# A change to a kernel

A Trainium2 kernel in raw Bass for eight cores. Each change is traced through the code before it is run; then its result is given, and at the end why.

## The inputs

From the reference program:

~~~python
D_MODEL = 1024
BATCH = 4
SEQ = 8192
DEPTH = 1
GLA_HEADS = 4
GLA_DV = D_MODEL // GLA_HEADS
GLA_DK = GLA_DV // 2
GLA_RANK = 16
GLA_TAU = 16.0
GLA_CHUNK = 64
SWA_HD = 64
SWA_HEADS = D_MODEL // SWA_HD
SWA_KV_HEADS = 2
SWA_WINDOW = 128
ROPE_DIM = SWA_HD // 4
ROPE_THETA = 500000.0
D_FF = 2816
CONV_W = 3
N_BRANCH = 2
LN_EPS = 1e-5
RMS_EPS = 1e-6
ALPHA = (2.0 * DEPTH) ** 0.25
BETA = (8.0 * DEPTH) ** -0.25
N_MOD = 6
SPLITS = (
    GLA_HEADS * GLA_DK,
    GLA_HEADS * GLA_DK,
    GLA_HEADS * GLA_DV,
    GLA_HEADS * GLA_DV,
    GLA_RANK,
    SWA_HEADS * SWA_HD,
    SWA_KV_HEADS * SWA_HD,
    SWA_KV_HEADS * SWA_HD,
    N_BRANCH * D_MODEL,
)
D_IN = sum(SPLITS)
SPLIT_POINTS = tuple(int(v) for v in np.cumsum(SPLITS)[:-1])
def setup_inputs(seed: int = 0) -> dict:
    key = jax.random.key(seed)
    ks = jax.random.split(key, 20)
    f32 = jnp.float32
    L, D = DEPTH, D_MODEL
    nrm = lambda k, shape, s: jax.random.normal(k, shape, f32) * s
    return {
        "x": nrm(ks[0], (BATCH, SEQ, D), 1.0),
        "c": nrm(ks[1], (BATCH, D), 1.0),
        "positions": jnp.broadcast_to(jnp.arange(SEQ, dtype=jnp.int32), (BATCH, SEQ)),
        "w_ada": nrm(ks[2], (L, D, N_MOD * D), 0.5 * D ** -0.5),
        "b_ada": nrm(ks[3], (L, N_MOD * D), 0.01),
        "w_in": nrm(ks[4], (L, D, D_IN), D ** -0.5),
        "gla_w_lr": nrm(ks[5], (L, GLA_RANK, GLA_HEADS * GLA_DK), GLA_RANK ** -0.5),
        "gla_b_lr": nrm(ks[6], (L, GLA_HEADS * GLA_DK), 0.01),
        "gla_norm_g": 1.0 + nrm(ks[7], (L, GLA_DV), 0.01),
        "swa_sinks": nrm(ks[8], (L, SWA_HEADS), 1.0),
        "w_o": nrm(ks[9], (L, D, D), BETA * D ** -0.5),
        "ln1_g": 1.0 + nrm(ks[10], (L, D), 0.01),
        "ln1_b": nrm(ks[11], (L, D), 0.01),
        "w_up": nrm(ks[12], (L, D, 2 * D_FF), D ** -0.5),
        "conv_w": nrm(ks[13], (L, CONV_W, 2 * D_FF), CONV_W ** -0.5),
        "conv_b": nrm(ks[14], (L, 2 * D_FF), 0.01),
        "w_down": nrm(ks[15], (L, D_FF, D), BETA * D_FF ** -0.5),
        "ln2_g": 1.0 + nrm(ks[16], (L, D), 0.01),
        "ln2_b": nrm(ks[17], (L, D), 0.01),
    }
~~~

## The kernel

This version passes the check below. Parts that the changes do not touch are left out, as marked.

~~~python
import numpy as np
from contextlib import ExitStack
import concourse.bass as bass
import concourse.mybir as mybir
from concourse.bass_utils import run_bass_kernel_spmd
F32 = mybir.dt.float32
BF16 = mybir.dt.bfloat16
I32 = mybir.dt.int32
AF = mybir.ActivationFunctionType
ALU = mybir.AluOpType
D = 1024
KC = 8
DFF = 2816
NUP = 44
# ... lines 15 to 22 left out
NPRE = 31
NSUB = 33
NTILE = 8
GROUPS = [list(range(i, min(i + 4, NPRE))) for i in range(0, NPRE, 4)]
NG = len(GROUPS)
# ... lines 28 to 30 left out
class Sig:
    def __init__(self, nc, st, name):
        self.sem = st.enter_context(nc.semaphore(name))
        self.n = 0
        self.value = {}
    def up(self, *event):
        self.n += 1
        self.value[event] = self.n
        return 1
    def landed(self, *event):
        self.n += 16
        self.value[event] = self.n
        return 16
    def of(self, *event):
        return self.value[event] if self.counted else 1
# ... lines 46 to 51 left out
class Region:
    def __init__(self, nc, start, end):
        self.nc, self.at, self.end = nc, start, end
    def put(self, name, shape, dt=F32):
        size = int(np.prod(shape[1:])) * (2 if dt == BF16 else 4)
        start = self.at
# ... lines 58 to 64 stand in the diff
        if g == NG:
# ... lines 66 to 91 stand in the diff
        runs = {"s": s, "t": s - 1, "w": s - 2, "n": s + 1}
        out += [(name, runs[run], a) for name, run, a in step if 0 <= runs[run] < NSUB]
    return out
PE_STEP = [("lra", "s", 0), ("kv", "s", 0), ("sc", "t", 0), ("wo", "w", 0), ("wo", "w", 1), ("sc", "t", 1), ("v", "s", 0), ("kqT", "t", 0), ("z", "s", 0),
# ... lines 96 to 98 left out
ACT_STEP = [("lra", "s", 0), ("kv", "s", 0), ("sc", "t", 0), ("v", "s", 0), ("sc", "t", 1), ("kqT", "t", 0), ("z", "s", 0), ("v", "s", 1), ("ln1", "w", 0),
            ("sc", "t", 2), ("qb", "s", 0), ("qb", "s", 1), ("D", "s", 0), ("sc", "t", 3), ("o", "t", 0), ("ln", "n", 0), ("r", "s", 0), ("r", "s", 1),
            ("swaT", "s", 0), ("ga", "s", 0), ("ga", "s", 1), ("xT", "n", 0), ("gb", "s", 0), ("gb", "s", 1), ("y", "t", 0)]
DVE_STEP = [("sc", "t", 0), ("kv", "s", 0), ("wo", "w", 0), ("wo", "w", 1), ("sc", "t", 1), ("ln1", "w", 0), ("A", "t", 0), ("z", "s", 0), ("U", "t", 0),
# ... lines 103 to 122 stand in the diff
def build():
    nc = bass.Bass("TRN2", target_bir_lowering=False)
    def din(name, shape, dt=F32):
        return nc.dram_tensor(name, list(shape), dt, kind="ExternalInput").ap()
    def dscr(name, shape, dt=BF16):
        return nc.dram_tensor(name, list(shape), dt, kind="Internal").ap()
# ... lines 129 to 140 left out
    ln_rows_d = din("ln_rows", [4, D])
# ... lines 142 to 154 left out
    with st:
        def sig(name):
            return Sig(nc, st, name)
# ... lines 158 to 164 left out
        w_o = wreg.put("w_o_sb", [128, KC, D], BF16)
# ... lines 166 to 168 left out
        c_start = ident_at - 11040
# ... lines 170 to 186 left out
        kT = creg.put("kT", [128, 2, 128], BF16)
# ... lines 188 to 191 left out
        mv = creg.put("mv", [128, 8, 2])
        rn = creg.put("rn", [128, 8, 3])
# ... lines 194 to 205 left out
        eps_ln, eps_rms, one_col, mhalf = small[:, 0:1], small[:, 1:2], small[:, 2:3], small[:, 3:4]
# ... lines 207 to 212 left out
        qtm = r2.put("qtm", [128, 16, 64], BF16)
# ... lines 214 to 218 left out
        ln_bc = r2.put("ln_bc", [128, 2, D])
        P = r2.put("P", [128, 16, 128], BF16)
        T = r2.put("T", [128, 4, 256], BF16)
# ... lines 222 to 228 left out
        kqT = r2.put("kqT", [128, 8, 128], BF16)
        sil = r2.put("sil", [128, D], BF16)
        RA = r2.put("RA", [128, D], BF16)
        SB = r2.put("SB", [128, D], BF16)
        qT = r2.put("qT", [128, 8, 128], BF16)
        U = r2.put("U", [128, 4, 256])
# ... lines 235 to 239 left out
        ktm = r2.put("ktm", [128, 128], BF16)
        ybf = Region(nc, p2_at, early_end).put("ybf", [128, D], BF16)
        yT = Region(nc, kqT_at, c_start).put("yT", [128, KC, 128], BF16)
        gate1 = Region(nc, gate1_at, c_start).put("gate1", [128, D])
        stage = [ya, tb]
# ... lines 245 to 253 left out
        hp_at = r1.at
# ... lines 255 to 257 left out
        G = r1.put("G", [128, 4, D])
        r1 = Region(nc, hTp_at, c_start)
# ... lines 260 to 267 stand in the diff
        posi = al.put("posi", [128, NSUB + 1], I32)
# ... lines 269 to 287 left out
        acc = [r3.put("acc%d" % i, [128, 512]) for i in range(5)]
# ... lines 289 to 293 left out
        edge = r3.put("edge", [128, NUP, 2])
# ... lines 295 to 300 left out
        w_col = {("k", 0): 272, ("q", 0): 784, ("v", 0): 1296, ("v", 1): 1808, ("qb", 0): 2320, ("qb", 1): 2832, ("r", 0): 3344, ("r", 1): 3856,
                 ("ga", 0): 4368, ("ga", 1): 4880, ("gb", 0): 5392, ("gb", 1): 5904}
# ... lines 303 to 311 stand in the diff
        ln3s = [k for k in norms3 if k[0] == "ln"]
# ... lines 313 to 319 left out
        aidx = {key: i for i, key in enumerate(acc_uses)}
        d_cst, d_cb, d_flag, d_ccol, d_wlr, d_gn, d_sink, d_pos, d_sc1, d_sh1, d_bcol, d_lnbc, d_gate1, d_wsm, d_c3, d_mod3, d_cast_up, d_cast_down = (
# ... lines 322 to 328 left out
        d_stage = [sig("d_stage%d" % i) for i in range(2)]
# ... lines 330 to 334 left out
        p_pre, p_mix, p_ffn = sig("p_pre"), sig("p_mix"), sig("p_ffn")
        a_silc, a_trig, a_xn, a_hTp, a_lraP, a_z, a_w, a_kTM, a_GT, a_U, a_hT, a_lra, a_v, a_kv, a_qtm, a_kqT, a_P, a_es, a_E, a_e, a_sq, \
            a_rms, a_qT, a_kT, a_sil, a_RA, a_SB, a_yT, a_h2T, a_halo, a_acc, a_gelu, a_norm = (
            sig("a_" + n) for n in ("silc", "trig", "xn", "hTp", "lraP", "z", "w", "kTM", "GT", "U", "hT", "lra", "v", "kv", "qtm", "kqT", "P",
                "es", "E", "e", "sq", "rms", "qT", "kT", "sil", "RA", "SB", "yT", "h2T", "halo", "acc", "gelu", "norm"))
        v_c, v_sc, v_ang, v_row, v_one, v_stat, v_hTp, v_ls, v_scan, v_tot, v_kout, v_s0, v_G, v_Gb, v_GT, v_hT, v_ropek, v_ropeq, v_cp, v_m, v_AT, v_U, \
# ... lines 341 to 348 stand in the diff
        sigs += list(d_w.values())
# ... lines 350 to 360 left out
        def sync_program(sy):
            def const(s, dst, src):
                sy.dma_start(out=dst, in_=src).then_inc(s.sem, s.landed())
            def load_x(m):
                src = x_main[m * 128:(m + 1) * 128, :] if m >= 0 else x_pre[(m + NPRE) * 128:(m + NPRE + 1) * 128, :]
                if m >= 4:
                    sy.wait_ge(d_xo[xslot(m - 4)].sem, d_xo[xslot(m - 4)].of(m - 4))
                elif m - 4 >= -NPRE:
                    sy.wait_ge(a_xn.sem, a_xn.of(m - 4))
                sy.dma_start(out=xr[xslot(m)][:, :], in_=src).then_inc(d_x[xslot(m)].sem, d_x[xslot(m)].landed(m))
            def load_rowb(i):
                v, hh = ADA[i]
                sy.dma_start(out=rowb[i % 2][:, :], in_=b_ada_d[:, v * D + hh * 512:v * D + hh * 512 + 512]).then_inc(
                    d_rowb[i % 2].sem, d_rowb[i % 2].landed(i))
            def row(i):
                v, hh = ADA[i]
                sy.wait_ge(v_row.sem, v_row.of(i))
                sy.dma_start(out=s_rows[v:v + 1, hh * 512:hh * 512 + 512], in_=rowb[i % 2][:, :]).then_inc(
                    d_rowo[i % 2].sem, d_rowo[i % 2].landed(i))
                if i + 2 < 12:
                    sy.wait_ge(d_rowo[i % 2].sem, d_rowo[i % 2].of(i))
                    load_rowb(i + 2)
# ... lines 383 to 405 left out
            sy.wait_ge(p_mix.sem, p_mix.of("kv", -1))
            for i in range(2):
                sy.wait_ge(d_rowo[i].sem, d_rowo[i].of(10 + i))
            const(d_sc1, sc1row[:, :], s_rows[1:2, :].partition_broadcast(128))
            const(d_sh1, sh1row[:, :], s_rows[0:1, :].partition_broadcast(128))
# ... lines 411 to 422 stand in the diff
            for s in range(NSUB + 2):
                if s == NSUB:
                    sy.wait_ge(d_cast_up.sem, d_cast_up.of(7))
                    for j in range(11):
                        key = up_key[j]
                        sy.wait_ge(p_mix.sem, p_mix.of(key[0], NSUB - 1, key[1]))
                        sy.dma_start(out=w_up[j][:, :, :], in_=s_up.rearrange("(k p) c -> p k c", p=128)[:, :, j * 512:(j + 1) * 512]).then_inc(
                            d_wup[j].sem, d_wup[j].landed())
# ... lines 431 to 437 left out
            def load_xa(i, s):
                k = lidx3[("ln", i, s)]
                if k >= 2:
                    sy.wait_ge(a_xn.sem, a_xn.of(*ln3s[k - 2][1:]))
                r0 = 128 + i * 512 + s * 128 if i >= 0 else 0
                sy.wait_ge(d_xo[xslot(r0 // 128)].sem, d_xo[xslot(r0 // 128)].of(r0 // 128))
                sy.dma_start(out=xas[k % 2][:, :], in_=s_x1[r0:r0 + 128, :]).then_inc(d_xa[k % 2].sem, d_xa[k % 2].landed(i, s))
            def load_xb(i, s):
                k = 4 * i + s
                if k >= 2:
                    u = k - 2
                    sy.wait_ge(d_out[k % 2].sem, d_out[k % 2].of(u // 4, u % 4))
                r0 = 128 + k * 128
                sy.dma_start(out=xbs[k % 2][:, :], in_=s_x1[r0:r0 + 128, :]).then_inc(d_xb[k % 2].sem, d_xb[k % 2].landed(i, s))
# ... lines 452 to 481 left out
        def tensor_program(te):
            rings = {"a": (0, 1, 2, 3), "k": (4, 5, 6, 7), "proj": (0, 1, 2), "att": (3, 4, 5, 6, 7), "up": (0, 1, 2, 3), "down": (4, 5), "xt": (6, 7)}
            turn, freed = {}, {}
            def take(ring, use, s, *event):
                i = turn.get(ring, 0)
                turn[ring] = i + 1
                b = rings[ring][i % len(rings[ring])]
                if b in freed:
                    s0, event0 = freed[b]
                    te.wait_ge(s0.sem, s0.of(*event0))
                freed[b] = (s, event)
                bank_of[use] = b
                return banks[b]
            def done(m, s, *event):
                m.then_inc(s.sem, s.up(*event))
            def row(i):
                bk = take("a", ("row", i), v_row, i)
                te.wait_ge(d_w[slab_key[i]].sem, d_w[slab_key[i]].of("ada", i))
                for kc in range(KC):
                    m = te.matmul(bk[0:1, :], lhsT=sc_bf[:, kc:kc + 1], rhs=w512[slab_key[i]][:, kc, :], start=(kc == 0), stop=(kc == KC - 1))
                done(m, p_pre, "row", i)
# ... lines 503 to 530 left out
            def pre_k(g, h):
# ... lines 532 to 538 left out
            def pre_kT(g, i):
                subs = range(2 * i, min(2 * i + 2, len(GROUPS[g])))
                bkb = take("a", ("pkT", g, i), a_kTM, g, i)[:, :].bitcast(BF16)
                te.wait_ge(v_kout.sem, v_kout.of(g, 3))
# ... lines 543 to 546 left out
            def pre_G(g, i):
                h, half = i // 2, i % 2
# ... lines 549 to 555 left out
            def kvlast(g, a):
                bk = take("a", ("kv", -1), v_ropek, -1)
                for kc in range(KC):
# ... lines 559 to 571 stand in the diff
                    te.wait_ge(d_w[("v", h // 2)].sem, d_w[("v", h // 2)].of())
# ... lines 573 to 576 left out
            def mod(g, a):
# ... lines 578 to 583 left out
                                          start=(kc == 0), stop=(kc == KC - 1))
# ... lines 585 to 604 stand in the diff
                    m = te.matmul(bk[:, 0:rhs.shape[2]], lhsT=hTs[s % 2][:, kc, :], rhs=rhs[:, kc, :], start=(kc == 0), stop=(kc == KC - 1))
                done(m, p_mix, *use)
            def have_w(s, key):
                if s == 0:
                    te.wait_ge(d_w[key].sem, d_w[key].of())
            def lra(s, a):
                bk = take("proj", ("lra", s), a_lra, s)
                te.wait_ge(a_hT.sem, a_hT.of(s))
                te.wait_ge(v_hT.sem, v_hT.of(s))
# ... lines 614 to 616 left out
            def kv(s, a):
                proj(("kv", s), s, w_sm[:, :, 16:272], v_ropek, s)
            def z(s, a):
                bk = take("proj", ("z", s), v_ls, s)
# ... lines 621 to 626 stand in the diff
                proj(("qb", s, j), s, w512[("qb", j)], v_ropeq, s, j)
# ... lines 628 to 635 left out
            def ga(s, j):
                have_w(s, ("ga", j))
                proj(("ga", s, j), s, w512[("ga", j)], a_RA, s, j)
            def gb(s, j):
                have_w(s, ("gb", j))
                proj(("gb", s, j), s, w512[("gb", j)], a_SB, s, j)
            def D_(s, a):
# ... lines 643 to 649 left out
            def kqT_(t, a):
# ... lines 651 to 710 left out
            def swaT(s, a):
                if s >= 0:
                    bkb = take("att", ("qT", s), a_qT, s)[:, :].bitcast(BF16)
                    te.wait_ge(g_qtm.sem, g_qtm.of(s))
# ... lines 715 to 719 left out
                te.wait_ge(g_ktm.sem, g_ktm.of(s))
                done(te.transpose(bkb[:, 0:128], ktm[:, :], ident_bf[:, :]), p_mix, "kT", s)
            def y(t, a):
                bkb = take("att", ("y", t), a_yT, t)[:, :].bitcast(BF16)
                te.wait_ge(g_y.sem, g_y.of(t))
# ... lines 725 to 727 left out
            def wo(t, j):
                bk = take("att", ("wo", t, j), v_x, t, j)
                te.wait_ge(a_yT.sem, a_yT.of(t))
                if t == 0 and j == 0:
                    te.wait_ge(g_wo.sem, g_wo.of(KC - 1))
# ... lines 733 to 742 stand in the diff
                bkb = take("xt", ("xT3", i, s), *((a_h2T, i, s) if s % 2 == 0 else (v_h2T, i, s)))[:, :].bitcast(BF16)
# ... lines 744 to 757 left out
            def up(i, p):
                if p == 0:
                    te.wait_ge(a_h2T.sem, a_h2T.of(i, 2))
# ... lines 761 to 767 stand in the diff
                    done(m, p_ffn, "up", i, p, e)
            def down(i, g):
                s, half = g // 2, g % 2
                bk = take("down", ("down", i, g), v_dn, i, g, "psum")
                for kk in range(22):
                    if i == 0 and g == 0 and kk in (0, 8, 16):
                        te.wait_ge(d_wdn[kk // 8].sem, d_wdn[kk // 8].of())
                    if g == 0:
                        te.wait_ge(g_f.sem, g_f.of(i, kk))
                    m = te.matmul(bk[:, :], lhsT=fbuf[:, kk, s * 128:(s + 1) * 128], rhs=w_down[:, kk, half * 512:(half + 1) * 512],
                                  start=(kk == 0), stop=(kk == 21))
                done(m, p_ffn, "down", i, g)
            units = {"xT": xT3, "halo": halo_, "up": up, "down": down}
# ... lines 781 to 783 left out
        def scalar_program(ac):
# ... lines 785 to 787 left out
            def after(s, *event):
                ac.wait_ge(s.sem, s.of(*event))
            def act(out, in_, func, s, *event, **kw):
                ac.activation(out=out, in_=in_, func=func, **kw).then_inc(s.sem, s.up(*event))
# ... lines 792 to 837 left out
            def pre_k(g, h):
# ... lines 839 to 844 left out
            def pre_kT(g, i):
# ... lines 846 to 850 left out
            def GT_(g, h):
                bkb = full(p_pre, ("GT", h), "GT", h)[:, :].bitcast(BF16).rearrange("p (k f) -> p k f", k=KC)
                act(GT[:, h, :, :], bkb, AF.Copy, a_GT, h)
            def S_(g, h):
                bk = full(p_pre, ("S", h), "S", h)
                act(U[:, h, :], bk[:, 0:256], AF.Copy, a_U, h)
            def kv(s, a):
                bk = full(p_mix, ("kv", s), "kv", s)
                if s < 0:
                    after(g_init, "vb")
                else:
                    if s >= 2:
                        after(p_mix, "pv", s - 2, 1)
                    after(p_mix, "kT", s - 1)
# ... lines 865 to 881 stand in the diff
                if n == 0:
                    after(v_one, "col")
                if n >= 2:
                    after(p_mix, "gb", n - 2, 1)
                for kc in range(4):
                    act(hTs[n % 2][:, kc, :], bkb[:, kc * 128:(kc + 1) * 128], AF.Identity, a_hT, *((n,) if kc == 3 else (n, kc)),
                        scale=modcol[:, 1, kc:kc + 1], bias=modcol[:, 0, kc:kc + 1])
            def lra(s, a):
# ... lines 890 to 902 left out
            def v(s, j):
# ... lines 904 to 909 stand in the diff
                if t:
                    after(p_mix, "o", t - 1, 1)
                act(kqT[:, :, :], bkb, AF.Copy, a_kqT, t)
            def sc(t, u):
# ... lines 914 to 925 left out
            def qb(s, j):
# ... lines 927 to 930 left out
            def D_(s, a):
# ... lines 932 to 959 left out
            def ga(s, j):
# ... lines 961 to 964 left out
            def gb(s, j):
# ... lines 966 to 982 left out
            def ln1(t, a):
# ... lines 984 to 991 stand in the diff
                    units[name](s, a)
# ... lines 993 to 997 left out
            def ln3_(i, s):
# ... lines 999 to 1002 left out
            def xT3(i, s):
# ... lines 1004 to 1015 left out
            def acc_free(key):
# ... lines 1017 to 1022 left out
                        after(v_dn, u[1], u[2])
# ... lines 1024 to 1030 stand in the diff
                    c = 2 * p + e
                    bk = full(p_ffn, ("up", i, p, e), "up", i, p, e)
# ... lines 1033 to 1036 left out
                    act(halos[(i + 1) % 2][:, c, :], bk[:, 510:512], AF.Copy, a_halo, i, c)
                    a = acc_free(("up", i, p, e))
# ... lines 1039 to 1051 stand in the diff
        def vector_program(ve):
            def full(s, use, *event):
                ve.wait_ge(s.sem, s.of(*event))
                return banks[bank_of[use]]
            def after(s, *event):
                ve.wait_ge(s.sem, s.of(*event))
            def done(m, s, *event):
                m.then_inc(s.sem, s.up(*event))
# ... lines 1060 to 1066 left out
            def consts(g, a):
# ... lines 1068 to 1100 left out
            def row(i):
                after(d_rowb[i % 2], i)
                bk = full(p_pre, ("row", i), "row", i)
                done(ve.tensor_tensor(out=rowb[i % 2][:, :], in0=rowb[i % 2][:, :], in1=bk[0:1, :], op=ALU.add), v_row, i)
# ... lines 1105 to 1174 left out
            def Gb_(g, h):
# ... lines 1176 to 1184 left out
            def GT_(g, h):
# ... lines 1186 to 1194 left out
            def kv(s, a):
                bk = full(a_kv, ("kv", s), s)
                if s < 0:
                    after(a_trig, "cos")
                    after(p_pre, "kT", NG - 1, 1)
                if s >= 1:
                    after(g_qtm, s - 1)
# ... lines 1202 to 1215 stand in the diff
            def xT(n, a):
                bkb = full(p_mix, ("xT", n, 1), "xT", n, 1)[:, :].bitcast(BF16)
                if n >= 2:
                    after(p_mix, "gb", n - 2, 1)
                if n == 0:
                    after(v_one, "col")
                for c in range(4):
                    kc = 4 + c
                    done(ve.tensor_scalar(out=hTs[n % 2][:, kc, :], in0=bkb[:, c * 128:(c + 1) * 128], scalar1=modcol[:, 1, kc:kc + 1],
                                          scalar2=modcol[:, 0, kc:kc + 1], op0=ALU.mult, op1=ALU.add), v_hT, *((n,) if c == 3 else (n, c)))
# ... lines 1226 to 1229 left out
            def sc(t, u):
# ... lines 1231 to 1342 left out
            def ga(s, j):
# ... lines 1344 to 1347 left out
            def wo(t, j):
                bk = full(p_mix, ("wo", t, j), "wo", t, j)
                x = xr[xslot(t)][:, j * 512:(j + 1) * 512]
                done(ve.scalar_tensor_tensor(out=x, in0=x, scalar=float(ALPHA), in1=bk[:, :], op0=ALU.mult, op1=ALU.add), v_x, t, j)
# ... lines 1352 to 1358 stand in the diff
                    units[name](s, a)
            after(g_aff, NSUB - 1)
            def ln3_(i, s):
# ... lines 1362 to 1364 left out
            def xT3(i, s):
# ... lines 1366 to 1385 left out
            def edge_(i, a):
                if i == 0:
# ... lines 1388 to 1394 stand in the diff
                after(v_edge, i, 1)
# ... lines 1396 to 1399 left out
            def up(i, p):
                for e in range(2):
# ... lines 1402 to 1405 left out
                    done(ve.scalar_tensor_tensor(out=a[:, 1:512], in0=bk[:, 0:511], scalar=cw[:, 1, c:c + 1], in1=a[:, 1:512],
# ... lines 1407 to 1415 stand in the diff
                key = ("down", i, g)
# ... lines 1417 to 1424 left out
                done(ve.tensor_tensor(out=tmp[:, :], in0=bk[:, :], in1=gate2[:, half * 512:(half + 1) * 512], op=ALU.mult), v_dn, i, g, "psum")
# ... lines 1426 to 1432 left out
            units = {"ln": ln3_, "xT": xT3, "halo": halo_, "edge": edge_, "up": up, "down": down, "out": out}
# ... lines 1434 to 1436 left out
        def pool_program(po):
            def after(s, *event):
                po.wait_ge(s.sem, s.of(*event))
            def done(m, s, *event):
                m.then_inc(s.sem, s.up(*event))
            def cast(dst, c0, n, s):
                po.dma_start(out=dst[:, :, :], in_=w_in_d.rearrange("(k p) c -> p k c", p=128)[:, :, c0:c0 + n]).then_inc(s.sem, s.landed())
# ... lines 1444 to 1465 left out
            def rstd(key, mv_, rn_, eps, half, index, keys, last_use):
                par = index[key] % mv_.shape[1]
                after(v_stat, key)
                if last_use:
                    after(*last_use)
                done(po.tensor_tensor(out=rn_[:, par, 0:1], in0=mv_[:, par, 1:2], in1=eps, op=ALU.add), g_rstd, key, 0)
                after(g_rstd, key, 0)
                done(po.tensor_tensor(out=rn_[:, par, 1:2], in0=rn_[:, par, 0:1], in1=half, op=ALU.pow), g_rstd, key, 1)
                after(g_rstd, key, 1)
                done(po.tensor_scalar(out=rn_[:, par, 2:3], in0=mv_[:, par, 0:1], scalar1=rn_[:, par, 1:2], scalar2=-1.0, op0=ALU.mult, op1=ALU.mult),
                     g_rstd, key)
            def used(key):
                i = nidx[key] - 8
                if i < 0:
                    return None
                u = norms[i]
                return {"p": (a_xn, u[1] - NPRE), "ln": (a_xn, u[1]), "ln1": (a_norm, u[1])}[u[0]]
# ... lines 1483 to 1512 left out
            for name, g, a in POOL_RUN:
                if name == "ln":
                    pre_ln(g, a)
                elif name == "casts":
# ... lines 1517 to 1526 stand in the diff
                rope_k(s)
            def qb(s, j):
# ... lines 1529 to 1534 left out
            def T_(s, a):
# ... lines 1536 to 1547 left out
            def ga(s, j):
# ... lines 1549 to 1558 left out
            def ln1(t, a):
# ... lines 1560 to 1562 left out
                if t == 0:
                    after(d_lnbc, 1)
# ... lines 1565 to 1571 stand in the diff
                if name in units:
                    units[name](s, a)
                if name == "ln1" and s < len(casts):
                    dst, src, sg = casts[s]
                    po.dma_start(out=dst, in_=src).then_inc(sg.sem, sg.landed(s if s < 8 else s - 8))
            po.memset(small3[:, 0:1], LN_EPS)
            done(po.memset(small3[:, 1:2], -0.5), g_init3)
# ... lines 1579 to 1591 stand in the diff
                after(a_norm, i, s)
# ... lines 1593 to 1599 stand in the diff
        programs = (tensor_program, scalar_program, vector_program, pool_program, sync_program)
# ... lines 1601 to 1627 left out
    qa, ka, va, ra, lra, qb, kb, vb, gates = np.split(w_in, sp, axis=1)
    qb = np.concatenate([np.concatenate([qb[:, 64 * h:64 * h + 64], qb[:, 64 * (h + 8):64 * (h + 8) + 64]], axis=1) for h in range(8)], axis=1)
    w_all = np.ascontiguousarray(np.concatenate([lra, kb, vb, ka, qa, va, qb, ra, gates], axis=1))
    order = np.concatenate([np.concatenate([np.arange(128 * p, 128 * p + 128), DFF + np.arange(128 * p, 128 * p + 128)]) for p in range(22)])
# ... lines 1632 to 1653 left out
        first = max(start - 128, 0)
# ... lines 1655 to 1663 left out
def kernel(x, c, positions, w_ada, b_ada, w_in, gla_w_lr, gla_b_lr, gla_norm_g, swa_sinks,
           w_o, ln1_g, ln1_b, w_up, conv_w, conv_b, w_down, ln2_g, ln2_b):
    B, S, _ = x.shape
    half = S // 2
# ... lines 1668 to 1677 left out
~~~

## The check

Each version is built for the chip and then run in the instruction-level simulator with its race detector on. The run must end, and the outputs must be finite and agree with the reference within bounds. A version can fail by a data race, a semaphore race, a deadlock, NaN or inf, wrong values, a read of memory that it has not written, or a refusal by the build. The simulator fills memory that was never written with NaN and refuses most reads of bytes that still belong to an earlier tile. The race detector takes semaphore waits and drains, with what follows from them, as order. Queue order serves between TensorE's matmuls and transposes, except in the row-tile case below; on another engine it does not order a compute instruction's write after an earlier compute instruction's read, whatever the distance. It also counts as data races, when nothing orders them, two engines on one PSUM bank and 32-partition quadrant, reads included; two matmuls from different row tiles of one tiling mode into one bank and quadrant; and two Pool instructions in which different Q7 cores both read or both write the same 16 partitions, the cores being counted from each operand's start partition. A wait on an engine's compute instruction covers its earlier compute instructions. Most reads of SBUF or PSUM bytes last written under another tensor's name are refused, padding included.

## Change 1, to the kernel above

~~~diff
--- before.py
+++ after.py
@@ -58,7 +58,7 @@
         self.at = (start + size + 31) // 32 * 32
         assert self.at <= self.end, (name, self.at, self.end)
         return self.nc.alloc_sbuf_tensor_at(name, list(shape), dt, offset=start)
-def pre_steps(first, step, last=()):
+def pre_steps(first, step):
     out = list(first)
     for g in range(NG + 1):
         groups = {"g": g, "b": g - 1, "n": g + 1}
@@ -66,26 +66,23 @@
             out.append(("kvlast", 0, 0))
         for name, group, a in step:
             k = groups[group]
-            if 0 <= k < NG and not (name == "ln" and a >= len(GROUPS[k])):
+            if 0 <= k < NG and not (name == "ln" and a >= len(GROUPS[k])) and not (name in ("ln0", "xT0") and k < NG - 1):
                 out.append((name, k, a))
         out += [("row", 0, i) for i in ROWS.get(g, ())]
-    return out + list(last)
+    return out
 PE_FIRST = [("mod", 0, 0)] + [("xT", 0, i) for i in range(4)]
 PE_PRE = [("lra", "g", 0), ("k", "g", 0), ("z", "g", 0), ("z", "g", 1), ("kT", "b", 0), ("kT", "b", 1), ("k", "g", 1), ("z", "g", 2), ("z", "g", 3),
           ("G", "b", 0), ("G", "b", 1), ("k", "g", 2), ("G", "b", 2), ("G", "b", 3), ("k", "g", 3), ("G", "b", 4), ("G", "b", 5),
-          ("xT", "n", 0), ("xT", "n", 1), ("xT", "n", 2), ("xT", "n", 3), ("G", "b", 6), ("G", "b", 7)]
-PE_LAST = [("GT", 0, 0), ("GT", 0, 1), ("S", 0, 0), ("GT", 0, 2), ("S", 0, 1), ("GT", 0, 3), ("S", 0, 2), ("S", 0, 3)]
+          ("xT", "n", 0), ("xT", "n", 1), ("xT", "n", 2), ("xT", "n", 3), ("xT0", "b", 0), ("G", "b", 6), ("G", "b", 7)]
 ACT_FIRST = [("ln", 0, 0), ("ln", 0, 1), ("ln", 0, 2), ("ln", 0, 3), ("trig", 0, 0), ("xT", 0, 0), ("xT", 0, 2)]
-ACT_PRE = [("lra", "g", 0), ("z", "g", 0), ("z", "g", 1), ("kT", "b", 0), ("kT", "b", 1), ("w", "g", 0), ("z", "g", 2), ("w", "g", 1), ("ln", "n", 0),
+ACT_PRE = [("lra", "g", 0), ("z", "g", 0), ("z", "g", 1), ("kT", "b", 0), ("kT", "b", 1), ("ln0", "b", 0), ("w", "g", 0), ("z", "g", 2), ("w", "g", 1), ("ln", "n", 0),
            ("z", "g", 3), ("w", "g", 2), ("ln", "n", 1), ("ln", "n", 2), ("w", "g", 3), ("ln", "n", 3), ("xT", "n", 0), ("xT", "n", 2)]
-ACT_LAST = [("GT", 0, 0), ("GT", 0, 2), ("S", 0, 0), ("S", 0, 1), ("S", 0, 2), ("S", 0, 3)]
 DVE_FIRST = [("ln", 0, 0), ("ln", 0, 1), ("ln", 0, 2), ("ln", 0, 3), ("consts", 0, 0), ("mod", 0, 0), ("xT", 0, 1), ("xT", 0, 3)]
-DVE_PRE = [("ln", "n", 0), ("ln", "n", 1), ("z", "g", 0), ("z", "g", 1), ("w", "g", 0), ("G", "b", 0), ("z", "g", 2), ("G", "b", 1), ("w", "g", 1),
+DVE_PRE = [("ln0", "b", 0), ("ln", "n", 0), ("ln", "n", 1), ("z", "g", 0), ("z", "g", 1), ("w", "g", 0), ("G", "b", 0), ("z", "g", 2), ("G", "b", 1), ("w", "g", 1),
            ("ln", "n", 2), ("G", "b", 2), ("z", "g", 3), ("G", "b", 3), ("w", "g", 2), ("ln", "n", 3), ("G", "b", 4), ("w", "g", 3), ("G", "b", 5),
            ("xT", "n", 1), ("xT", "n", 3), ("G", "b", 6), ("G", "b", 7)]
-DVE_LAST = [("Gb", 0, 0), ("Gb", 0, 1), ("Gb", 0, 2), ("GT", 0, 1), ("Gb", 0, 3), ("GT", 0, 3)]
 POOL_FIRST = [("ln", 0, 0), ("ln", 0, 1), ("ln", 0, 2), ("ln", 0, 3)]
-POOL_PRE = [("ln", "n", 0), ("ln", "n", 1), ("ln", "n", 2), ("ln", "n", 3), ("casts", "g", 0)]
+POOL_PRE = [("ln0", "b", 0), ("ln", "n", 0), ("ln", "n", 1), ("ln", "n", 2), ("ln", "n", 3), ("casts", "g", 0)]
 def mix_steps(step):
     out = []
     for s in range(NSUB + 2):
@@ -103,20 +100,40 @@
             ("sc", "t", 2), ("qb", "s", 0), ("qb", "s", 1), ("D", "s", 0), ("pt", "t", 0), ("ln", "n", 0), ("sc", "t", 3), ("q", "s", 0), ("o", "t", 0),
             ("k", "s", 0), ("pv", "t", 0), ("pt", "t", 1), ("pv", "t", 1), ("ga", "s", 1), ("xT", "n", 0)]
 POOL_STEP = [("kv", "s", 0), ("ln1", "w", 0), ("qb", "s", 1), ("ln", "n", 0), ("D", "s", 0), ("y", "t", 0), ("ga", "s", 1)]
+PE_JOIN = {("v", 0, 0): [("GT", 0, 0)], ("v", 0, 1): [("GT", 0, 1)], ("qb", 0, 0): [("S", 0, 0), ("GT", 0, 2)], ("qb", 0, 1): [("S", 0, 1), ("GT", 0, 3)],
+           ("D", 0, 0): [("S", 0, 2)], ("q", 0, 0): [("S", 0, 3)]}
+ACT_JOIN = {("z", 0, 0): [("GT", 0, 0)], ("v", 0, 1): [("S", 0, 0)], ("qb", 0, 0): [("GT", 0, 2), ("S", 0, 1)], ("qb", 0, 1): [("S", 0, 2)],
+            ("D", 0, 0): [("S", 0, 3)]}
+DVE_JOIN = {("xT", 0, 0): [("Gb", 0, 0), ("Gb", 0, 1)], ("kv", 0, 0): [("Gb", 0, 2)], ("z", 0, 0): [("GT", 0, 1), ("Gb", 0, 3)],
+            ("qb", 0, 0): [("GT", 0, 3)]}
+POOL_JOIN = {("kv", 0, 0): [("wo", 0, 0), ("wo", 0, 1)], ("qb", 0, 1): [("wo", 0, 2)], ("ln", 1, 0): [("wo", 0, 3)],
+             ("D", 0, 0): [("wo", 0, kc) for kc in range(4, 8)]}
+def joined(order, places):
+    out = []
+    for unit in order:
+        out.append(unit)
+        out += places.get(unit, ())
+    return out
 def ffn_order():
     out = [("ln", -1, 0), ("xT", -1, 0)]
     for s in range(4):
         out += [("ln", 0, s)] + ([("halo", 0, 0)] if s == 3 else []) + [("xT", 0, s)]
     for i in range(NTILE):
         out += [("edge", i, 0)]
-        out += [("up", i, p) for p in range(22)]
         more = i + 1 < NTILE
+        for p in range(22):
+            out += [("up", i, p)]
+            if more and p in (15, 18):
+                out += [("ln", i + 1, p // 18)]
+        out += [("last", i, 21)]
+        if more:
+            out += [("xT", i + 1, 0), ("xT", i + 1, 1)]
         for g in range(8):
             out += [("down", i, g)]
-            if more and g < 4:
-                out += [("ln", i + 1, g)]
-            if more and 2 <= g < 6:
-                out += [("xT", i + 1, g - 2)]
+            if more and g in (0, 2):
+                out += [("ln", i + 1, 2 + g // 2)]
+            if more and g in (3, 5):
+                out += [("xT", i + 1, 2 + g // 4)]
             if g % 2:
                 out += [("out", i, g // 2)]
     return out
@@ -260,8 +277,8 @@
         sc1row = r1.put("sc1row", [128, D])
         sh1row = r1.put("sh1row", [128, D])
         free = [i for i in range(3) if i != (NG - 1) % 3]
-        Gb = Region(nc, hp_at + free[0] * 8192, c_start).put("Gb", [128, 4, D], BF16)
-        GT = Region(nc, hp_at + free[1] * 8192, c_start).put("GT", [128, 4, KC, 128], BF16)
+        Gb = Region(nc, hp_at + free[1] * 8192, c_start).put("Gb", [128, 4, D], BF16)
+        GT = Region(nc, hp_at + free[0] * 8192, c_start).put("GT", [128, 4, KC, 128], BF16)
         al = Region(nc, p2_at, early_end)
         cbt = al.put("cbt", [128, 384])
         al.at = p2_at + 2048
@@ -303,9 +320,10 @@
         up_key = [("v", 0), ("v", 1), ("qb", 0), ("qb", 1), ("q", 0), ("k", 0), ("r", 0), ("r", 1), ("ga", 0), ("ga", 1), ("gb", 0)]
         FFN = ffn_order()
         PE_RUN, ACT_RUN, DVE_RUN, POOL_RUN = (pre_steps(*orders) for orders in (
-            (PE_FIRST, PE_PRE, PE_LAST), (ACT_FIRST, ACT_PRE, ACT_LAST), (DVE_FIRST, DVE_PRE, DVE_LAST), (POOL_FIRST, POOL_PRE)))
-        PE_MIX, ACT_MIX, DVE_MIX, POOL_MIX = ([("ln", 0, 0), ("xT", 0, 0)] + mix_steps(step) for step in (PE_STEP, ACT_STEP, DVE_STEP, POOL_STEP))
-        norms = [("p",) + (g * 4 + s,) for name, g, s in DVE_RUN if name == "ln"] + [(name, i) for name, i, a in DVE_MIX if name in ("ln", "ln1")]
+            (PE_FIRST, PE_PRE), (ACT_FIRST, ACT_PRE), (DVE_FIRST, DVE_PRE), (POOL_FIRST, POOL_PRE)))
+        PE_MIX, ACT_MIX, DVE_MIX, POOL_MIX = (joined([("xT", 0, 0)] + mix_steps(step), places) for step, places in (
+            (PE_STEP, PE_JOIN), (ACT_STEP, ACT_JOIN), (DVE_STEP, DVE_JOIN), (POOL_STEP, POOL_JOIN)))
+        norms = [("p",) + (g * 4 + s,) for name, g, s in DVE_RUN if name == "ln"] + [("ln", 0)] + [(name, i) for name, i, a in DVE_MIX if name in ("ln", "ln1")]
         nidx = {key: i for i, key in enumerate(norms)}
         norms3 = [(name, i, a) for name, i, a in FFN if name in ("ln", "out")]
         nidx3 = {key: i for i, key in enumerate(norms3)}
@@ -341,8 +359,8 @@
             v_ein, v_qm, v_km, v_PT, v_den, v_tb, v_tb2, v_ya, v_RA, v_x, v_h2T, v_halo, v_edge, v_acc, v_dn = (
             sig("v_" + n) for n in ("c", "sc", "ang", "row", "one", "stat", "hTp", "ls", "scan", "tot", "kout", "s0", "G", "Gb", "GT", "hT", "ropek", "ropeq",
                 "cp", "m", "AT", "U", "ein", "qm", "km", "PT", "den", "tb", "tb2", "ya", "RA", "x", "h2T", "halo", "edge", "acc", "dn"))
-        g_init, g_rstd, g_wo, g_ktm, g_qtm, g_T, g_RA, g_y, g_aff, g_init3, g_f, g_out = (
-            sig("g_" + n) for n in ("init", "rstd", "wo", "ktm", "qtm", "T", "RA", "y", "aff", "init3", "f", "out"))
+        g_init, g_rstd, g_wo, g_ktm, g_qtm, g_T, g_RA, g_y, g_aff, g_init3, g_edge, g_f, g_out = (
+            sig("g_" + n) for n in ("init", "rstd", "wo", "ktm", "qtm", "T", "RA", "y", "aff", "init3", "edge", "f", "out"))
         sigs = [v for v in locals().values() if isinstance(v, Sig)]
         for group in (d_rowb, d_rowo, d_x, d_xo, d_stage, d_wup, d_wdn, d_xa, d_xb, d_out):
             sigs += group
@@ -411,12 +429,13 @@
             sy.wait_ge(p_pre.sem, p_pre.of("GT", 3))
             sy.wait_ge(v_Gb.sem, v_Gb.of(3))
             const(d_gate1, gate1[:, :], s_rows[2:3, :].partition_broadcast(128))
-            for i in range(2):
-                sy.dma_start(out=ln_bc[:, i, :], in_=ln_rows_d[i:i + 1, :].partition_broadcast(128)).then_inc(d_lnbc.sem, d_lnbc.landed(i))
             for kc in range(KC):
                 if kc >= 2:
                     sy.wait_ge(g_wo.sem, g_wo.of(kc - 2))
                 sy.dma_start(out=stage[kc % 2][:, :], in_=w_o_d[kc * 128:(kc + 1) * 128, :]).then_inc(d_stage[kc % 2].sem, d_stage[kc % 2].landed(kc))
+            sy.wait_ge(p_pre.sem, p_pre.of("S", 3))
+            for i in range(2):
+                sy.dma_start(out=ln_bc[:, i, :], in_=ln_rows_d[i:i + 1, :].partition_broadcast(128)).then_inc(d_lnbc.sem, d_lnbc.landed(i))
             def store_x1(t):
                 sy.wait_ge(g_aff.sem, g_aff.of(t))
                 sy.dma_start(out=s_x1[t * 128:(t + 1) * 128, :], in_=xr[xslot(t)][:, :]).then_inc(d_xo[xslot(t)].sem, d_xo[xslot(t)].landed(t))
@@ -559,13 +578,13 @@
                     m = te.matmul(bk[:, 0:256], lhsT=hTp[:, kc, 256:384], rhs=w_sm[:, kc, 16:272], start=(kc == 0), stop=(kc == KC - 1))
                 done(m, p_mix, "kv", -1)
             def GT_(g, h):
-                bkb = take("a", ("GT", h), *((a_GT, h) if h % 2 == 0 else (v_GT, h)))[:, :].bitcast(BF16)
+                bkb = take("k", ("GT", h), *((a_GT, h) if h % 2 == 0 else (v_GT, h)))[:, :].bitcast(BF16)
                 te.wait_ge(v_Gb.sem, v_Gb.of(h))
                 for kc in range(KC):
                     m = te.transpose(bkb[:, kc * 128:(kc + 1) * 128], Gb[:, h, kc * 128:(kc + 1) * 128], ident_bf[:, :])
                 done(m, p_pre, "GT", h)
             def S_(g, h):
-                bk = take("a", ("S", h), a_U, h)
+                bk = take("k", ("S", h), a_U, h)
                 s0 = a_GT if h % 2 == 0 else v_GT
                 te.wait_ge(s0.sem, s0.of(h))
                 if h % 2 == 0:
@@ -585,20 +604,16 @@
                 done(m, p_pre, "mod")
             te.wait_ge(v_sc.sem, v_sc.of())
             te.wait_ge(v_c.sem, v_c.of())
-            units = {"mod": mod, "xT": pre_xT, "lra": pre_lra, "z": pre_z, "k": pre_k, "kT": pre_kT, "G": pre_G, "kvlast": kvlast, "GT": GT_, "S": S_}
-            for name, g, a in PE_RUN:
-                if name == "row":
-                    row(a)
-                elif name in units:
-                    units[name](g, a)
             def xT(n, a):
                 te.wait_ge(a_xn.sem, a_xn.of(n))
                 for half in range(2):
-                    bkb = take("proj", ("xT", n, half), *((a_hT, n) if half == 0 else (v_hT, n)))[:, :].bitcast(BF16)
+                    bkb = take("proj" if n else "att", ("xT", n, half), *((a_hT, n) if half == 0 else (v_hT, n)))[:, :].bitcast(BF16)
                     for c in range(4):
                         kc = half * 4 + c
                         m = te.transpose(bkb[:, c * 128:(c + 1) * 128], xn[:, kc * 128:(kc + 1) * 128], ident_bf[:, :])
                     done(m, p_mix, "xT", n, half)
+            def xT0(g, a):
+                xT(0, 0)
             def proj(use, s, rhs, s0, *event):
                 bk = take("proj", use, s0, *event)
                 for kc in range(KC):
@@ -621,6 +636,7 @@
                 te.wait_ge(a_lra.sem, a_lra.of(s))
                 done(te.matmul(bk[:, :], lhsT=lraT[:, :], rhs=w_lr[:, :], start=True, stop=True), p_mix, "z", s)
             def v(s, j):
+                have_w(s, ("v", j))
                 proj(("v", s, j), s, w512[("v", j)], a_v, s, j)
             def qb(s, j):
                 have_w(s, ("qb", j))
@@ -733,10 +749,16 @@
                 for kc in range(KC):
                     m = te.matmul(bk[:, :], lhsT=yT[:, kc, :], rhs=w_o[:, kc, j * 512:(j + 1) * 512], start=(kc == 0), stop=(kc == KC - 1))
                 done(m, p_mix, "wo", t, j)
+            run_units = {"mod": mod, "xT": pre_xT, "lra": pre_lra, "z": pre_z, "k": pre_k, "kT": pre_kT, "G": pre_G, "kvlast": kvlast, "xT0": xT0}
+            for name, g, a in PE_RUN:
+                if name == "row":
+                    row(a)
+                elif name in run_units:
+                    run_units[name](g, a)
             swaT(-1, 0)
-            units = {"xT": xT, "lra": lra, "kv": kv, "z": z, "v": v, "qb": qb, "q": q, "k": k, "r": r, "ga": ga, "gb": gb, "D": D_, "kqT": kqT_, "A": A_,
+            units = {"GT": GT_, "S": S_, "xT": xT, "lra": lra, "kv": kv, "z": z, "v": v, "qb": qb, "q": q, "k": k, "r": r, "ga": ga, "gb": gb, "D": D_, "kqT": kqT_, "A": A_,
                      "U": U_, "o": o_, "sc": sc, "pt": pt, "pv": pv, "swaT": swaT, "y": y, "wo": wo}
-            for name, s, a in PE_MIX:
+            for name, s, a in PE_MIX[1:]:
                 if name in units:
                     units[name](s, a)
             def xT3(i, s):
@@ -761,7 +783,7 @@
                     te.wait_ge(v_h2T.sem, v_h2T.of(i, 3))
                 for e in range(2):
                     c = 2 * p + e
-                    bk = take("up", ("up", i, p, e), v_acc, i, p, e, "psum")
+                    bk = take("up", ("up", i, p, e), v_acc, i, p, e)
                     for kc in range(KC):
                         m = te.matmul(bk[:, :], lhsT=w_up[c // 4][:, kc, (c % 4) * 128:(c % 4 + 1) * 128], rhs=h2T[:, kc, :],
                                       start=(kc == 0), stop=(kc == KC - 1))
@@ -865,17 +887,15 @@
                 act(vb[:, vslot(s), :, 0:64], bk[:, 128:256].rearrange("p (g d) -> p g d", g=2), AF.Copy, a_kv, s, "v")
                 act(ktm[:, :].rearrange("p (g d) -> p g d", g=2)[:, :, 16:64], bk[:, 0:128].rearrange("p (g d) -> p g d", g=2)[:, :, 16:64],
                     AF.Copy, a_kv, s)
-            units = {"ln": pre_ln, "trig": trig, "xT": pre_xT, "lra": pre_lra, "z": pre_z, "w": pre_k, "kT": pre_kT, "GT": GT_, "S": S_}
-            for name, g, a in ACT_RUN:
-                if name == "kvlast":
-                    kv(-1, 0)
-                elif name in units:
-                    units[name](g, a)
+            def ln0(g, a):
+                ln(0, 0)
             def ln(n, a):
                 par = nidx[("ln", n)] % 8
                 after(g_rstd, ("ln", n))
                 if n:
                     after(p_mix, "xT", n - 1, 1)
+                else:
+                    after(v_kout, NG - 1, 3)
                 act(xn[:, :], xr[xslot(n)][:, :], AF.Identity, a_xn, n, scale=rn[:, par, 1:2], bias=rn[:, par, 2:3])
             def xT(n, a):
                 bkb = full(p_mix, ("xT", n, 0), "xT", n, 0)[:, :].bitcast(BF16)
@@ -904,6 +924,8 @@
                 bk = full(p_mix, ("v", s, j), "v", s, j)
                 if s >= 2 and j == 0:
                     after(p_mix, "o", s - 2, 1)
+                elif s == 0 and j == 0:
+                    after(p_pre, "GT", 0)
                 act(va[s % 2][:, j * 512:(j + 1) * 512], bk[:, :], AF.Copy, a_v, s, j)
             def kqT_(t, a):
                 bkb = full(p_mix, ("kqT", t), "kqT", t)[:, :].bitcast(BF16).rearrange("p (i t) -> p i t", i=8)
@@ -984,8 +1006,14 @@
                 par = nidx[("ln1", t)] % 8
                 after(g_rstd, ("ln1", t))
                 act(xr[xslot(t)][:, :], xr[xslot(t)][:, :], AF.Identity, a_norm, t, scale=rn[:, par, 1:2], bias=rn[:, par, 2:3])
+            run_units = {"ln": pre_ln, "trig": trig, "xT": pre_xT, "lra": pre_lra, "z": pre_z, "w": pre_k, "kT": pre_kT, "ln0": ln0}
+            for name, g, a in ACT_RUN:
+                if name == "kvlast":
+                    kv(-1, 0)
+                elif name in run_units:
+                    run_units[name](g, a)
             swaT(-1, 0)
-            units = {"ln": ln, "xT": xT, "lra": lra, "kv": kv, "z": z, "v": v, "kqT": kqT_, "sc": sc, "qb": qb, "D": D_, "o": o_, "r": r, "ga": ga, "gb": gb,
+            units = {"GT": GT_, "S": S_, "ln": ln, "xT": xT, "lra": lra, "kv": kv, "z": z, "v": v, "kqT": kqT_, "sc": sc, "qb": qb, "D": D_, "o": o_, "r": r, "ga": ga, "gb": gb,
                      "swaT": swaT, "y": y, "ln1": ln1}
             for name, s, a in ACT_MIX:
                 if name in units:
@@ -1024,7 +1052,7 @@
                 return acc[k % len(acc)]
             def gelu(i, p):
                 a = acc[aidx[("up", i, p, 0)] % len(acc)]
-                after(v_acc, i, p, 0)
+                after(g_edge, i, p, 0)
                 act(a[:, :], a[:, :], AF.Gelu, a_gelu, i, p)
             def up(i, p):
                 for e in range(2):
@@ -1039,13 +1067,10 @@
                     act(a[:, :], bk[:, :], AF.Identity, a_acc, i, p, e, scale=cw[:, 2, c:c + 1], bias=cb[:, c:c + 1])
                 if p:
                     gelu(i, p - 1)
-            def down(i, g):
-                if g == 0:
-                    gelu(i, 21)
             def out(i, s):
                 x = xbs[(4 * i + s) % 2]
                 norm3(("out", i, s), x[:, :], x[:, :], a_norm, i, s)
-            units = {"ln": ln3_, "xT": xT3, "up": up, "down": down, "out": out}
+            units = {"ln": ln3_, "xT": xT3, "up": up, "last": gelu, "out": out}
             for name, i, a in FFN:
                 if name in units:
                     units[name](i, a)
@@ -1202,14 +1227,8 @@
                 elif s == 0:
                     after(g_ktm, -1)
                 done(rotate(bk[:, 0:128], 2, 0, s, "k"), v_ropek, s)
-            units = {"ln": pre_ln, "consts": consts, "mod": mod, "xT": pre_xT, "z": pre_z, "w": pre_k, "G": pre_G, "Gb": Gb_, "GT": GT_}
-            for name, g, a in DVE_RUN:
-                if name == "row":
-                    row(a)
-                elif name == "kvlast":
-                    kv(-1, 0)
-                elif name in units:
-                    units[name](g, a)
+            def ln0(g, a):
+                ln(0, 0)
             def ln(n, a):
                 after(d_x[xslot(n)], n)
                 norm(("ln", n), xr[xslot(n)], stats, mv, nidx, norms)
@@ -1352,7 +1371,15 @@
             def ln1(t, a):
                 after(v_x, t, 1)
                 norm(("ln1", t), xr[xslot(t)], stats, mv, nidx, norms)
-            units = {"ln": ln, "xT": xT, "kv": kv, "z": z, "sc": sc, "A": A_, "U": U_, "qb": qb, "D": D_, "q": q, "k": k, "o": o_, "pt": pt, "pv": pv,
+            run_units = {"ln": pre_ln, "consts": consts, "mod": mod, "xT": pre_xT, "z": pre_z, "w": pre_k, "G": pre_G, "ln0": ln0}
+            for name, g, a in DVE_RUN:
+                if name == "row":
+                    row(a)
+                elif name == "kvlast":
+                    kv(-1, 0)
+                elif name in run_units:
+                    run_units[name](g, a)
+            units = {"Gb": Gb_, "GT": GT_, "ln": ln, "xT": xT, "kv": kv, "z": z, "sc": sc, "A": A_, "U": U_, "qb": qb, "D": D_, "q": q, "k": k, "o": o_, "pt": pt, "pv": pv,
                      "ga": ga, "wo": wo, "ln1": ln1}
             for name, s, a in DVE_MIX:
                 if name in units:
@@ -1388,7 +1415,7 @@
                     after(v_halo)
                 else:
                     after(a_halo, i - 1, NUP - 1)
-                    after(v_acc, i - 1, 21, 1)
+                    after(g_edge, i - 1, 21, 1)
                 h = halos[i % 2]
                 done(ve.tensor_tensor(out=edge[:, :, 0], in0=h[:, :, 0], in1=cw[:, 0, :], op=ALU.mult), v_edge, i, 0)
                 done(ve.tensor_tensor(out=edge[:, :, 1], in0=h[:, :, 1], in1=cw[:, 1, :], op=ALU.mult), v_edge, i, 1)
@@ -1407,9 +1434,7 @@
                                                  op0=ALU.mult, op1=ALU.add), v_acc, i, p, e, 1)
                     after(v_acc, i, p, e, 1)
                     done(ve.scalar_tensor_tensor(out=a[:, 2:512], in0=bk[:, 0:510], scalar=cw[:, 0, c:c + 1], in1=a[:, 2:512],
-                                                 op0=ALU.mult, op1=ALU.add), v_acc, i, p, e, "psum")
-                    after(v_acc, i, p, e, "psum")
-                    done(ve.tensor_tensor(out=a[:, 0:2], in0=a[:, 0:2], in1=edge[:, c, :], op=ALU.add), v_acc, i, p, e)
+                                                 op0=ALU.mult, op1=ALU.add), v_acc, i, p, e)
             def down(i, g):
                 s, half = g // 2, g % 2
                 x = xbs[(4 * i + s) % 2][:, half * 512:(half + 1) * 512]
@@ -1517,10 +1542,8 @@
                     casts_in(g, a)
                 elif name == "kvlast":
                     rope_k(-1)
-            after(d_gate1)
-            for kc in range(KC):
-                after(d_stage[kc % 2], kc)
-                done(po.tensor_tensor(out=w_o[:, kc, :], in0=stage[kc % 2][:, :], in1=gate1[:, :], op=ALU.mult), g_wo, kc)
+                elif name == "ln0":
+                    rstd(("ln", 0), mv, rn, eps_ln, mhalf, nidx, norms, used(("ln", 0)))
             def ln(n, a):
                 rstd(("ln", n), mv, rn, eps_ln, mhalf, nidx, norms, used(("ln", n)))
             def kv(s, a):
@@ -1565,7 +1588,12 @@
                 done(po.tensor_tensor(out=x[:, :], in0=x[:, :], in1=ln_bc[:, 0, :], op=ALU.mult), g_aff, t, "g")
                 after(g_aff, t, "g")
                 done(po.tensor_tensor(out=x[:, :], in0=x[:, :], in1=ln_bc[:, 1, :], op=ALU.add), g_aff, t)
-            units = {"ln": ln, "kv": kv, "qb": qb, "D": T_, "ga": ga, "y": y, "ln1": ln1}
+            def wo(zero, kc):
+                if kc == 0:
+                    after(d_gate1)
+                after(d_stage[kc % 2], kc)
+                done(po.tensor_tensor(out=w_o[:, kc, :], in0=stage[kc % 2][:, :], in1=gate1[:, :], op=ALU.mult), g_wo, kc)
+            units = {"wo": wo, "ln": ln, "kv": kv, "qb": qb, "D": T_, "ga": ga, "y": y, "ln1": ln1}
             casts = [(s_up[i * 128:(i + 1) * 128, :], w_up_d[i * 128:(i + 1) * 128, :], d_cast_up) for i in range(8)]
             casts += [(s_down[i * 256:(i + 1) * 256, :], w_down_d[i * 256:(i + 1) * 256, :], d_cast_down) for i in range(11)]
             for name, s, a in POOL_MIX:
@@ -1579,13 +1607,22 @@
             after(g_init3)
             def ln3_(i, s):
                 rstd(("ln", i, s), mv3, rn3, small3[:, 0:1], small3[:, 1:2], nidx3, norms3, used3(("ln", i, s)))
-            def up(i, p):
+            def product(i, p):
                 ag, av = (acc[aidx[("up", i, p, e)] % len(acc)] for e in range(2))
                 if p == 0 and i:
                     after(p_ffn, "down", i - 1, 7)
                 after(a_gelu, i, p)
-                after(v_acc, i, p, 1)
+                after(g_edge, i, p, 1)
                 done(po.tensor_tensor(out=fbuf[:, p, :], in0=ag[:, :], in1=av[:, :], op=ALU.mult), g_f, i, p)
+            def up(i, p):
+                if p == 0:
+                    after(v_edge, i)
+                for e in range(2):
+                    a = acc[aidx[("up", i, p, e)] % len(acc)]
+                    after(v_acc, i, p, e)
+                    done(po.tensor_tensor(out=a[:, 0:2], in0=a[:, 0:2], in1=edge[:, 2 * p + e, :], op=ALU.add), g_edge, i, p, e)
+                    if p and e == 0:
+                        product(i, p - 1)
             def out(i, s):
                 rstd(("out", i, s), mv3, rn3, small3[:, 0:1], small3[:, 1:2], nidx3, norms3, used3(("out", i, s)))
                 x = xbs[(4 * i + s) % 2]
@@ -1593,7 +1630,7 @@
                 done(po.tensor_tensor(out=x[:, :], in0=x[:, :], in1=ln3[:, 0, :], op=ALU.mult), g_out, i, s, "g")
                 after(g_out, i, s, "g")
                 done(po.tensor_tensor(out=x[:, :], in0=x[:, :], in1=ln3[:, 1, :], op=ALU.add), g_out, i, s)
-            units = {"ln": ln3_, "up": up, "out": out}
+            units = {"ln": ln3_, "up": up, "last": product, "out": out}
             for name, i, a in FFN:
                 if name in units:
                     units[name](i, a)
~~~

### Trace

1. Hunks in order.
- `pre_steps` loses `last` and admits `ln0`/`xT0` only for k = NG-1; the GT, Gb and S units leave the LAST lists.
- The JOIN tables place GT, S, Gb and Pool's `wo` after named step-0 units.
- `ffn_order` moves LN and xT of tile i+1 and adds `last`.
- `Gb` and `GT` swap slots.
- `norms` gets `("ln", 0)` by hand; signal `g_edge` is added.
- Sync loads `ln_bc` after S 3.
- GT and S take ring "k"; xT(0) takes "att"; `v` gains `have_w`.
- The `up` bank is freed by the last DVE tap. ACT `ln(0)` waits on `v_kout`, `v(0,0)` on GT 0. Gelu waits on `g_edge`.
- DVE drops the edge add; Pool gains it, with `product`; `w_o` scaling becomes unit `wo`.

2. Groups. NPRE = 31 gives groups 0-3 up to 28-30, so NG = 8. `xT0`/`ln0` with "b" pass only at g = 8, k = 7, each once. `ln` with "n" needs k < 8, so it does not run there. On DVE, `ln0` comes after the last prefix norm, so `norms` with `("ln", 0)` right after the prefix matches DVE's order. `used` looks back 8, and `mv` has 8 slots, so the indices agree.

3. Definition order. PE_RUN now runs after `wo` and the mix functions are defined, and `xT0` calls `xT(0, 0)`. `PE_MIX[1:]` drops `("xT",0,0)`. Its join on PE is empty, so nothing is lost there. ACT and DVE keep it, and DVE gets Gb 0 and Gb 1 behind it. No unit is orphaned: GT 0-3, S 0-3 and Gb 0-3 appear once on each engine concerned. GT 0 and 2 are on ACT, 1 and 3 on DVE, matching `h % 2`.

4. Does xT(0) on "att" stall the prefix? Its halves are the first "att" uses: turn 0 is bank 3, turn 1 bank 4. Bank 4 is freed by `v_hT 0`, produced by DVE after its own G 6 and G 7. If PE's G 6 or G 7 took bank 4, PE would wait on DVE and DVE on PE. The ring line of `pre_G` is left out. Were the 4 k and 8 G takes per group all on "k", 94 takes precede G 6 and 94 % 4 = 2, so banks 6 and 7. Were G on "a", the only overlap is bank 3, freed by ACT's xT(0), which needs no G. Neither arrangement closes a cycle.

5. Cycle check of step 0, proj banks by hand for the order lra, kv, v0, z, v1, qb0, qb1: banks 0, 1, 2, 0, 1, 2, 0.
- PE GT 0 follows v(0,0) and needs Gb 0, which DVE runs right after xT(0).
- ACT v(0,0) waits on p_pre GT 0; PE issues that without needing `a_v`.
- qb0 on bank 2 needs `a_v(0,0)`, which therefore arrives.
- qb1 on bank 0 needs `v_ls`; DVE z precedes its GT 1 wait, and PE's GT 1 is issued after v(0,1).
- S 1 needs `v_GT 1`; GT 3 needs Gb 3, just after DVE's GT 1.
The intermediate positions of PE_STEP are left out; on this order every wait points backward.

6. Does S 2 lock? PE issues D(0), then S 2. ACT runs S 2 after qb(0,1) and before its own D(0). If D held S 2's bank with an ACT release, ACT would wait for S 2 and S 2 for ACT. With the count of step 4, GT 0, GT 1, S 0, GT 2, S 1, GT 3, S 2 sit on 4, 5, 6, 7, 4, 5, 6. D's ring and release are left out, so this stays unproved. It is a risk, not a finding.

7. Pool's joined `wo`. `wo(0, 0)` waits on `d_gate1`, which sync issues after GT 3 and Gb 3. PE reaches GT 3 after qb(0,1). On the lines printed, PE, ACT and DVE need nothing of Pool past `kv(0)` before that point: `swaT`'s `g_qtm` belongs to a later unit if the step order puts it after qb. Sync then blocks on `g_wo(kc - 2)` up to g_wo 5, and on S 3. Pool's `wo 3` follows `ln(1)`, which needs x row 1. That row must have been loaded ahead of the stage loop. `load_x(m)` for m below 4 waits only on prefix norms, but its calls are left out.

8. Memory under the swap. (NG-1) % 3 = 1, so free = [0, 2]: GT moves to slot 0, Gb to slot 2. The stage and gate1 loads still wait on GT 3 and Gb 3, which end all Gb use, but GT is read until S 3. `ln_bc` now waits on S 3. Whether `ya`, `tb` or `gate1` touches slot 0 depends on left-out region lines. ACT's va write waits on GT 0: one Gb row is 1024 bf16 = 2048 bytes, as large as one va buffer, which fits a one-row overlap.

9. `ya` and `tb` after staging. `wo` 4 to 7 now follow `T_(0)`, so DVE's later writes of `ya`/`tb` need a Pool event after wo 7. `g_RA` from Pool's `ga(0,1)` is such an event; DVE's `o` body is left out. Nothing printed shows the order missing.

10. `ln_bc` is read by Pool at `ln1(0)` after `d_lnbc 1`; all eight `wo` sit in step 0, before that. PE `wo(0,0)` waits `g_wo` of 7. Closed.

11. FFN edge add. DVE's last tap writes `a[:, 2:512]` and raises `v_acc(i,p,e)`; Pool waits on exactly that, then adds `edge` to `a[:, 0:2]`, SBUF operands only, legal for GpSimd, which the Trainium skill's PSUM page bars from PSUM alone. Gelu waits on `g_edge(i,p,0)`, and product on `a_gelu` and `g_edge(i,p,1)`. The bank is freed by the same `v_acc`, whose instruction is the last PSUM reader. DVE's next `edge` waits for `g_edge(i-1,21,1)`, the last edge read.

12. Does Pool's order lock against the five `acc` buffers? Pool runs edge(p,0), product(p-1), edge(p,1). ACT's use 2p+1 reuses use 2p-4, which is (p-2,0), freed by product(p-2), run inside Pool's up(p-1). Use 2p needs product(p-3). ACT runs gelu(p-1) after up(p)'s two copies; those need at most product(p-2). First trip: p = 0 issues no product. Last: `last` gives gelu 21 and product 21 before the downs, and `down` kk = 21 waits on `g_f`. No cycle.

13. FFN reorder. ln(i+1,0) and (i+1,1) follow p = 15 and 18 (15 // 18 = 0, 18 // 18 = 1). xT 0 and 1 follow `last`; ln 2 and 3 at g = 0 and 2; xT 2 and 3 at g = 3 and 5 (3 // 4 = 0, 5 // 4 = 1). All four are present. At most two norms precede their transposes, where three did before. PE's xT3 follows its last `up`, so a wait on it covers the h2T reads. Sync's load order is left out.

14. Forecast. No printed line shows a fault; pass is ahead. The riskiest new access is Pool's read-modify-write of `a[:, 0:2]`, closed by `after(v_acc, i, p, e)` and gelu's `after(g_edge, i, p, 0)`. What remains is a step-0 deadlock over D's bank or sync's x loads, then a race over region overlaps.

Verdict before the run: it passes the check (chance of passing: 62 in 100).

### Result

The version passed the check. It also gave the right result on a Trainium2 chip.

## Why change 1 passed

A near version failed with a data race:

~~~text
RaceCondition: Single-core race (core 0)
READ(w_v0_43) without proper synchronization with prior op WRITE(w_v0_43) that updates d_w_v0 to 32, but this READ only waited on d_w_v0 >= 16. The prior op is SDMA packets on SWDGE queue 0 (qPoolDynamic) engines 0,1,2,3,4,5,6,7,8,9,10,11,12,13,14,15 (#22 on engine 0).
Prior Instruction I-32199 :  PL DMACopy out=[dt.bfloat16@w_v0_43_set:[[4096, 128], [512, 8], [1, 512]]] in=[dt.float32@w_in_set+1296:[[6416, 128], [821248, 8], [1, 512]]] queue=qPoolDynamic mode=Copy oob_is_err=True cce_op=AluOpType.bypass single_packet=False ant_dge_precooked=False  update:S[d_w_v0]+=16
[cut]
~~~

From that version to this one:

~~~diff
--- before.py
+++ after.py
@@ -579,5 +579,5 @@
                 done(m, p_mix, "kv", -1)
             def GT_(g, h):
-                bkb = take("a", ("GT", h), *((a_GT, h) if h % 2 == 0 else (v_GT, h)))[:, :].bitcast(BF16)
+                bkb = take("k", ("GT", h), *((a_GT, h) if h % 2 == 0 else (v_GT, h)))[:, :].bitcast(BF16)
                 te.wait_ge(v_Gb.sem, v_Gb.of(h))
                 for kc in range(KC):
@@ -585,5 +585,5 @@
                 done(m, p_pre, "GT", h)
             def S_(g, h):
-                bk = take("a", ("S", h), a_U, h)
+                bk = take("k", ("S", h), a_U, h)
                 s0 = a_GT if h % 2 == 0 else v_GT
                 te.wait_ge(s0.sem, s0.of(h))
@@ -637,4 +637,5 @@
                 done(te.matmul(bk[:, :], lhsT=lraT[:, :], rhs=w_lr[:, :], start=True, stop=True), p_mix, "z", s)
             def v(s, j):
+                have_w(s, ("v", j))
                 proj(("v", s, j), s, w512[("v", j)], a_v, s, j)
             def qb(s, j):
~~~

The fragile point is when the `v` weights have landed. In the kernel before the change, `PE_LAST` ran every `S_` before the mix steps. `S_(0)` and `S_(2)` carry `te.wait_ge(d_w[("v", h // 2)].sem, ...)`, so `v(0, 0)` and `v(0, 1)` needed no wait of their own.

`PE_JOIN` moves `S` 0 to after `qb(0, 0)` and `S` 2 to after `D(0)`. GT 0 now joins after `v(0, 0)`, and `v(0, 0)` now runs before `S` 0. The wait must therefore move to `v`, and `have_w(s, ("v", j))` supplies it in step 0.

The near version lacks that line. Its message names a DMA write of `w_v0_43` from `w_in_set+1296`, the `w_col` entry of `("v", 0)`, which raises `d_w_v0` to 32. The read had only waited for 16. That 16 is likely the slab's earlier `ada` load, which `row` waits for; the reader is likely the matmul of `v(0, 0)`, since the message is cut.

The deciding rule comes from the code and the DMA page: a wait that reaches only the count of a buffer's earlier load does not order a read after the load that refills it; a wait for the refilling load's full semaphore count does. The near diff also moves `GT_` and `S_` from ring "a" to "k". The message says nothing of banks, and that edit alone was not run.

The trace in hindsight. The forecast was right. One arm of step 4 does not hold as argued: ACT runs `swaT(-1, 0)` before its `xT(0)`, and PE runs its own `swaT(-1, 0)` after G 7. With G on "a", a take of bank 3 by G 6 or G 7 would close a cycle if ACT's unit, whose body is left out, waits for PE's. What decided it was the absence of a printed fault in steps 5, 11 and 12. The real risk was never tested: step 1 lists "`v` gains `have_w`", and step 3 accounts for the moved units but not for the `d_w` wait that moved with `S_`. Step 14 ranked the edge add first instead. Step 12 counts the five `acc` buffers over one tile's `up` uses only; `down` takes from them too, so the turn from one tile to the next was not counted. The pass settles, for the check, the doubts over D's bank (6), the x loads (7) and the regions (8, 9). Steps 4 to 9 and 13 leaned on left-out lines.

To carry over. When a unit that holds a weight-load wait is moved later on its queue, find every earlier reader of that buffer that relied on the wait and check that it now waits for the buffer's latest load count.
